# A change to a kernel

A Trainium2 kernel in raw Bass. Each change is traced through the code before it is run; then its result is given, and at the end why.

## The inputs

From the reference program:

~~~python
D_MODEL = 1024
BATCH = 1
SEQ = 1024
DEPTH = 1
MEM_LEN = 256
HEAD_DIM = 64
D_MIX = D_MODEL
W_CONV = D_MIX // 4
W_RWKV = D_MIX // 4
W_GMLP = D_MIX // 4
W_NSA = D_MIX - W_CONV - W_RWKV - W_GMLP
N_CONV_GROUPS = W_CONV // HEAD_DIM
N_RWKV_HEADS = W_RWKV // HEAD_DIM
N_GMLP_HEADS = W_GMLP // HEAD_DIM
N_NSA_HEADS = W_NSA // HEAD_DIM
CONV_WIDTH = 31
LORA_W = 64
LORA_A = 64
LORA_V = 32
LORA_G = 128
RWKV_COLS = 3 * W_RWKV + LORA_W + LORA_A + LORA_G
RWKV_SIZES = (W_RWKV, W_RWKV, W_RWKV, LORA_W, LORA_A, LORA_G)
GMLP_CHUNK = 128
CMP_LEN = 32
CMP_STRIDE = 16
CMP_HIDDEN = 256
SEL_LEN = 64
SEL_TOPN = 16
WINDOW = 512
Q_BLOCK = 128
ROPE_THETA = 10000.0
N_MEM_HEADS = 4
MEM_HEAD_DIM = D_MODEL // N_MEM_HEADS
N_EXPERTS = 16
N_EXPERT_GROUPS = 4
TOP_K = 2
D_EXPERT = 512
ALPHA = (2 * DEPTH) ** 0.25
BETA = (8 * DEPTH) ** -0.25
LN_EPS = 1e-5
RWKV_GN_EPS = 64e-5
NEG = -1e30
D_IN = sum(IN_SIZES)
kernel_name = 'hybrid_conv_rwkv7_gmlp_nsa_moe_deepnorm'
~~~

The reference program's inputs, by name, type and shape:

~~~text
x: float32 [1, 1024, 1024]
mem: float32 [1, 256, 1024]
ln_in_g: float32 [1024]
ln_in_b: float32 [1024]
w_in: float32 [1, 1024, 2700]
w_out: float32 [1, 1024, 1024]
conv_w: float32 [1, 31, 256]
conv_b: float32 [1, 256]
conv_gn_g: float32 [1, 256]
conv_gn_b: float32 [1, 256]
rwkv_mu: float32 [1, 1024]
rwkv_w0: float32 [1, 256]
rwkv_w_up: float32 [1, 64, 256]
rwkv_a0: float32 [1, 256]
rwkv_a_up: float32 [1, 64, 256]
rwkv_g_up: float32 [1, 128, 256]
rwkv_k_k: float32 [1, 256]
rwkv_k_a: float32 [1, 256]
rwkv_r_k: float32 [1, 256]
rwkv_gn_g: float32 [1, 256]
rwkv_gn_b: float32 [1, 256]
rwkv_v_down: float32 [0, 1024, 32]
rwkv_v_mu: float32 [0, 32]
rwkv_v0: float32 [0, 256]
rwkv_v_up: float32 [0, 32, 256]
gmlp_ln_g: float32 [1, 256]
gmlp_ln_b: float32 [1, 256]
gmlp_w_s: float32 [1, 4, 128, 128]
gmlp_b_s: float32 [1, 4, 128]
nsa_pe_k: float32 [1, 32, 64]
nsa_w1_k: float32 [1, 2048, 256]
nsa_w2_k: float32 [1, 256, 64]
nsa_pe_v: float32 [1, 32, 64]
nsa_w1_v: float32 [1, 2048, 256]
nsa_w2_v: float32 [1, 256, 64]
ln1_g: float32 [1, 1024]
ln1_b: float32 [1, 1024]
xa_wq: float32 [1, 1024, 1024]
xa_wk: float32 [1, 1024, 1024]
xa_wv: float32 [1, 1024, 1024]
xa_wo: float32 [1, 1024, 1024]
ln2_g: float32 [1, 1024]
ln2_b: float32 [1, 1024]
router_w: float32 [1024, 16]
router_bias: float32 [16]
moe_w_gate: float32 [1, 16, 1024, 512]
moe_w_up: float32 [1, 16, 1024, 512]
moe_w_down: float32 [1, 16, 512, 1024]
ln3_g: float32 [1, 1024]
ln3_b: float32 [1, 1024]
~~~

## The kernel

This version passes the check below. Parts that the changes do not touch are left out, as marked.

~~~python
from contextlib import ExitStack
import numpy as np
import concourse.bass as bass
from concourse import mybir
F32 = mybir.dt.float32
I32 = mybir.dt.int32
U32 = mybir.dt.uint32
ALU = mybir.AluOpType
ACT = mybir.ActivationFunctionType
AX = mybir.AxisListType.X
P = 128
D = 1024
T = 1024
# ... lines 14 to 16 left out
TAPS = 31
HD = 64
# ... lines 19 to 25 left out
CONV_V, CONV_G, RW_R, RW_K, RW_V, RW_LORA, RW_GD, GM_U, NS_Q, NS_KVC, NS_KSW = 0, 2, 4, 6, 8, 10, 11, 12, 14, 16, 17
# ... lines 27 to 29 left out
    def __init__(self, eng, sem, start=0):
        self.eng, self.sem, self.start, self.count = eng, sem, start, 0
# ... lines 32 to 47 left out
def stage_input(nc, A, sem, sb, ps, M, actT, proj, nat):
    with ExitStack() as ctx:
# ... lines 50 to 67 left out
        nat_done, nat_kept = sem("nat_done"), sem("nat_kept")
# ... lines 69 to 71 left out
        cw = ctx.enter_context(nc.sbuf_tensor("conv_w", [P, 2, TAPS + 1], F32))
        block = ctx.enter_context(nc.Block())
        @block.gpsimd
        def _(pool):
            nc.gpsimd.memset(zero[:, :], 0.0).then_inc(zeroed, 1)
            pool.wait_ge(zeroed, 1)
            for n in range(NTILE):
                pool.dma_start(A["y_dram"][n], zero[:, :]).then_inc(y_zero, 16)
            pool.wait_ge(y_zero, 16 * NTILE)
# ... lines 81 to 98 left out
        def _(dve):
# ... lines 100 to 114 left out
            for n in range(TAPS):
                for c in range(2):
                    acc = proj[:, CONV_V + c, :]
                    tap = conv_in[:, c, n:n + T]
                    if n == 0:
                        last = nc.vector.tensor_scalar(acc, tap, cw[:, c, 0:1], cw[:, c, TAPS:TAPS + 1], ALU.mult, ALU.add)
                    else:
                        last = nc.vector.scalar_tensor_tensor(out=acc, in0=tap, scalar=cw[:, c, n:n + 1], in1=acc,
# ... lines 123 to 186 left out
def stage_nsa(nc, A, sem, ps, M, actT, proj, nat):
    NC = T // 16 - 1
    SCALE = HD ** -0.5
    SEL, WIN, CMP = range(3)
    units = [(i, kind) for i in range(TT) for kind in (SEL, WIN, CMP)]
    NU = len(units)
    def blocks(u):
# ... lines 194 to 200 left out
    NG = len(groups)
    assert NG % 2 == 0
    bank = {SEL: ps[:, 0:2, :].rearrange("p b n -> p (b n)"), WIN: ps[:, 2:4, :].rearrange("p b n -> p (b n)"), CMP: ps[:, 4, :]}
    with ExitStack() as ctx:
        def sb(name, shape):
            return ctx.enter_context(nc.sbuf_tensor(name, shape, F32))
# ... lines 207 to 211 left out
        kcT, vc = sb("k_cmp_T", [HD, NC]), sb("v_cmp", [NC, HD])
# ... lines 213 to 217 left out
        causal, old = masks[:, 0:P], masks[:, P:2 * P]
# ... lines 219 to 226 left out
        w1_in, cst_in, q_out, q_in = sem("w1_in"), [sem(f"nsa_cst{n}") for n in range(4)], sem("q_out"), sem("q_in")
# ... lines 228 to 232 left out
        scored, maxed, exped, p_turned, pv_done, o_used = (sem(n) for n in "scored maxed exped p_turned pv_done o_used".split())
        kept = [sem("pT_kept_dve"), sem("pT_kept_act")]
        o_turned, o_kept = sem("o_turned"), sem("o_kept")
        rope_tiles = [NS_Q, NS_Q + 1, NS_KSW]
        block = ctx.enter_context(nc.Block())
# ... lines 238 to 285 left out
        def _(dve):
# ... lines 287 to 290 left out
            for half in range(2):
                nc.vector.tensor_tensor(blk[:, 16 * half:16 * half + 16, :], by16[:, :, half:half + NC],
                                        pe_kv[:, 16 * half:16 * half + 16].unsqueeze(2).to_broadcast([P, 16, NC]),
                                        ALU.add).then_inc(blk_ready, 1)
            dve.wait_ge(cst_in[1], 16)
            for n in range(6):
# ... lines 297 to 304 left out
                nc.vector.tensor_tensor(y, rope_tmp[:, 0, :], rope_tmp[:, 1, :], ALU.add).then_inc(rope_done, 1)
# ... lines 306 to 308 left out
            nc.vector.tensor_copy(vc[:, :], ps[0:NC, 5, 0:HD]).then_inc(cmp_ready, 1)
            dve.sem_inc(o_used, 1)
            dve.wait_ge(gates_ready, 1)
            def row_max(u, h):
                i, kind = units[u]
                n = blocks(u)[1] * P if kind != CMP else NC
                dve.wait_ge(scored, h * NU + u + 1)
                nc.vector.tensor_reduce(small[:, 0, u:u + 1], bank[kind][:, 0:n], AX, ALU.max).then_inc(neg_chain, 1)
# ... lines 317 to 319 left out
            def finish(u, h):
# ... lines 321 to 329 left out
                src = ps[:, 7, 0:HD]
# ... lines 331 to 352 left out
            for c in range(2):
                dve.wait_ge(o_turned, c + 1)
                nc.vector.tensor_copy(proj[:, NS_Q + c, :], ps[:, 2 * c:2 * c + 2, :].rearrange("p b n -> p (b n)")).then_inc(o_kept, 1)
        @block.tensor
        def _(pe):
            pe.wait_ge(cst_in[0], 16)
# ... lines 359 to 373 left out
            pe.wait_ge(cst_in[3], 16)
# ... lines 375 to 384 left out
            def scores(u, h):
# ... lines 386 to 389 left out
                at = slice(i * P, i * P + P)
# ... lines 391 to 406 left out
                mm.then_inc(scored, 1)
# ... lines 408 to 452 left out
def stage_gmlp(nc, A, sem, ps, M, actT, proj, nat):
    with ExitStack() as ctx:
        def sb(name, shape):
            return ctx.enter_context(nc.sbuf_tensor(name, shape, F32))
# ... lines 457 to 463 left out
        chain, cst_in = sem("gmlp_dve"), [sem(f"gmlp_cst{n}") for n in range(4)]
# ... lines 465 to 467 left out
        block = ctx.enter_context(nc.Block())
# ... lines 469 to 471 left out
        def _(sp):
            sp.dma_start(gb[:, :, :], A["gmlp_ln"]).then_inc(cst_in[0], 16)
            sp.dma_start(wsT[:, :, :], A["gmlp_wT"]).then_inc(cst_in[1], 16)
            sp.dma_start(bs[:, :, :], A["gmlp_bs"]).then_inc(cst_in[2], 16)
            sp.dma_start(vec[:, :, :], A["conv_gn"]).then_inc(cst_in[3], 16)
        @block.gpsimd
        def _(pool):
            pool.wait_ge(cst_in[1], 16)
            nc.gpsimd.affine_select(out=wsT[:, :, :], in_=wsT[:, :, :], pattern=[[0, NH], [1, P]], compare_op=ALU.is_ge,
                                    fill=0.0, base=0, channel_multiplier=-1).then_inc(w_ready, 1)
        @block.scalar
        def _(act):
# ... lines 484 to 492 left out
            act.wait_ge(cst_in[3], 16)
# ... lines 494 to 498 left out
        def _(dve):
# ... lines 500 to 506 left out
            for t in range(TT):
                last = nc.vector.tensor_scalar(nat[:, t, 0:256], nat[:, t, 0:256], mv[:, t, 0:1], mv[:, t, 3:4],
# ... lines 509 to 511 left out
            dve.wait_ge(cst_in[0], 16)
            v = nat[:, :, 0:256]
            link(nc.vector.tensor_tensor(v, v, gb[:, 0:1, :].to_broadcast([P, TT, 256]), ALU.mult))
            nc.vector.tensor_tensor(v, v, gb[:, 1:2, :].to_broadcast([P, TT, 256]), ALU.add).then_inc(v_ready, 1)
# ... lines 516 to 520 left out
            dve.wait_ge(cst_in[2], 16)
# ... lines 522 to 546 left out
def stage_out(nc, A, sem, ps, M, tag, lhs, w_dram, ln_dram, res_dram, y_dram, actT):
    with ExitStack() as ctx:
        def sb(name, shape):
            return ctx.enter_context(nc.sbuf_tensor(tag + name, shape, F32))
# ... lines 551 to 561 left out
        block = ctx.enter_context(nc.Block())
        @block.sync
        def _(sp):
            for n in range(2):
                sp.dma_start(w[:, :, n * HALF:(n + 1) * HALF], w_dram[:, :, n * HALF:(n + 1) * HALF]).then_inc(w_in[n], 16)
            sp.dma_start(gb[:, :, :], ln_dram).then_inc(gb_in, 16)
            for t in range(TT):
                if t >= 2:
                    sp.wait_ge(summed, t - 1)
                sp.dma_start(res[:, t % 2, :], res_dram[t]).then_inc(res_in[t % 2], 16)
        @block.scalar
        def _(act):
            def keep(t):
                act.wait_ge(turned, t + 1)
                nc.scalar.copy(actT[:, :, t * P:(t + 1) * P],
# ... lines 577 to 588 left out
        def _(dve):
            link = Chain(dve, chain)
            dve.wait_ge(gb_in, 16)
            for t in range(TT):
# ... lines 593 to 595 left out
                nc.vector.scalar_tensor_tensor(out=z[:, j, :], in0=res[:, j, :], scalar=ALPHA,
                                               in1=ps[:, 2 * j:2 * j + 2, :].rearrange("p b n -> p (b n)"),
                                               op0=ALU.mult, op1=ALU.add).then_inc(summed, 1)
# ... lines 599 to 604 left out
        def _(pe):
            def turn(t):
# ... lines 607 to 609 left out
                for k in range(KT):
                    tr = nc.tensor.transpose(ps[:, 4 + 2 * (t % 2) + k // 4, (k % 4) * P:(k % 4 + 1) * P],
                                             yb[:, t % 2, k * P:(k + 1) * P], M.ident)
# ... lines 613 to 626 left out
def stage_rwkv(nc, A, sem, ps, M, actT, proj):
    C = 64
    NCH = T // C
    LEVELS = 6
    DECAY = -float(np.exp(-0.5))
    with ExitStack() as ctx:
        def sb(name, shape):
            return ctx.enter_context(nc.sbuf_tensor("rk_" + name, shape, F32))
# ... lines 635 to 639 left out
        cm = sb("cmask", [P, 5, 2, C])
        i2 = sb("i2", [P, C])
        lw, cum, ag, tmp = sb("lw", [P, 2, T]), sb("cum", [P, 2, T]), sb("a", [P, 2, T]), sb("tmp", [P, 2, T])
        reset = sb("reset", [P, T])
        w_end = sb("w_end", [P, 2, NCH])
        AR = actT[:, 0:4, :].rearrange("p (q x) t -> p q x t", x=2)
        Bt, Kt = actT[:, 4:6, :], actT[:, 6:8, :]
        R, K, V = proj[:, RW_R:RW_R + 2, :], proj[:, RW_K:RW_K + 2, :], proj[:, RW_V:RW_V + 2, :]
        lora, gd = proj[:, RW_LORA, :], proj[:, RW_GD, :]
        gate, bonus = proj[:, CONV_G:CONV_G + 2, :], proj[:, NS_KVC:NS_KVC + 2, :]
        kk = Bt
        i2_in, set_chain, o_kept = s("i2_in"), s("set_chain"), s("o_kept")
        cst_in, chain = [s(f"cst{n}") for n in range(4)], s("dve")
# ... lines 653 to 655 left out
        with nc.Block() as block:
            @block.sync
            def _(sp):
                for n, (dst, name) in enumerate(((vec[:, :, 0:7], "rk_vec"), (mu[:, :], "rk_mu"), (up[:, :, :], "rk_up"),
                                                 (cm[:, :, :, :], "rk_masks"))):
                    sp.dma_start(dst, A[name]).then_inc(cst_in[n], 16)
            @block.scalar
            def _(act):
                act.dma_start(i2[:, :], A["rk_i2"]).then_inc(i2_in, 16)
# ... lines 665 to 667 left out
                act.wait_ge(cst_in[0], 16)
                for n, (dst, col) in enumerate(((lw, 0), (ag, 1))):
                    for c in range(2):
                        act.wait_ge(up_done, 2 * n + c + 1)
                        src = ps[:, 4 * n + 2 * c:4 * n + 2 * c + 2, :].rearrange("p b n -> p (b n)")
                        nc.scalar.activation(dst[:, c, :], src, ACT.Sigmoid, bias=vec[:, c, col:col + 1]).then_inc(up_kept, 1)
                for c in range(2):
                    act.wait_ge(gate_done, c + 1)
                    nc.scalar.copy(gate[:, c, :], ps[:, 2 * c:2 * c + 2, :].rearrange("p b n -> p (b n)")).then_inc(gate_kept, 1)
# ... lines 677 to 680 left out
                nc.scalar.activation(tmp[:, :, :], cum[:, :, :], ACT.Exp).then_inc(exp_ready, 1)
                act.wait_ge(exp_ready, 1)
                nc.scalar.activation(cum[:, :, :], cum[:, :, :], ACT.Exp, scale=-1.0).then_inc(exp_ready, 1)
                nc.scalar.activation(lw[:, :, :], lw[:, :, :], ACT.Exp).then_inc(exp_ready, 1)
            @block.tensor
            def _(pe):
                pe.wait_ge(cst_in[2], 16)
# ... lines 688 to 714 left out
            def _(dve):
                link = Chain(dve, chain)
                tt = nc.vector.tensor_tensor
                dve.wait_ge(cst_in[1], 16)
                for n in (6, 0, 2, 4):
# ... lines 720 to 722 left out
                    for c in range(2):
                        last = nc.vector.scalar_tensor_tensor(out=y[:, c, :], in0=tmp[:, c, :], scalar=mu[:, n + c:n + c + 1],
                                                              in1=y[:, c, :], op0=ALU.mult, op1=ALU.add)
                    link(last)
                    if n == 6:
                        dve.sem_inc(shifted, 1)
                dve.wait_ge(cst_in[0], 16)
                link(nc.vector.tensor_scalar(vec[:, :, 7:8], vec[:, :, 3:4], -1.0, 1.0, ALU.mult, ALU.add))
                for c in range(2):
                    last = nc.vector.tensor_scalar(kk[:, c, :], K[:, c, :], vec[:, c, 2:3], None, ALU.mult)
                link(last)
                tt(tmp[:, :, :], kk, kk, ALU.mult).then_inc(sq_ready, 1)
                dve.wait_ge(norm_ready, 1)
                link(nc.vector.tensor_scalar(tmp[:, :, :], tmp[:, :, :], 1e-12, None, ALU.max))
                link(nc.vector.reciprocal(tmp[:, :, :], tmp[:, :, :]))
                link(tt(kk, kk, tmp[:, :, :], ALU.mult))
                dve.wait_ge(up_kept, 4)
                for c in range(2):
                    last = nc.vector.tensor_scalar(tmp[:, c, :], ag[:, c, :], vec[:, c, 3:4], vec[:, c, 7:8], ALU.mult, ALU.add)
                link(last)
                link(tt(K, K, tmp[:, :, :], ALU.mult))
                for c in range(2):
                    last = nc.vector.scalar_tensor_tensor(out=bonus[:, c, :], in0=R[:, c, :], scalar=vec[:, c, 4:5],
                                                          in1=K[:, c, :], op0=ALU.mult, op1=ALU.mult)
                last.then_inc(bonus_in, 1)
                nc.vector.memset(reset[:, :], 1.0).then_inc(set_chain, 1)
                dve.wait_ge(set_chain, 1)
                link(nc.vector.memset(reset[:, :].rearrange("p (c t) -> p c t", t=C)[:, :, 0:1], 0.0))
                link(nc.vector.tensor_scalar(lw[:, :, :], lw[:, :, :], DECAY, None, ALU.mult))
                for c in range(2):
                    last = nc.vector.tensor_tensor_scan(cum[:, c, :], reset[:, :], lw[:, c, :], 0.0, ALU.mult, ALU.add)
                link(last)
                tt(lw[:, :, :], cum[:, :, :], lw[:, :, :], ALU.subtract).then_inc(cum_ready, 1)
                link(tt(ag[:, :, :], kk, ag[:, :, :], ALU.mult))
                dve.wait_ge(bonus_sum, 1)
                link(nc.vector.scalar_tensor_tensor(out=bonus, in0=ps[:, 0:4, :].rearrange("p (c b) n -> p c (b n)", c=2),
                                                    scalar=float(HD), in1=V, op0=ALU.mult, op1=ALU.mult))
                dve.wait_ge(exp_ready, 3)
                tt(AR[:, :, 1, :], R, tmp[:, :, :], ALU.mult)
                nc.vector.tensor_copy(w_end[:, :, :], tmp[:, :, C - 1:T:C])
                tt(Kt, K, cum[:, :, :], ALU.mult)
# ... lines 764 to 778 stand in the diff
        names = "bd scored masked nat nat_kept ak ak_kept yprod yadd sqd sq_kept sqT_kept g1 g1_turned g1T_kept u u_kept o m s_kept".split()
# ... lines 780 to 908 stand in the diff
            @block.scalar
            def _(act):
                for n in range(4):
                    act.wait_ge(gn[2], n + 1)
                    nc.scalar.activation(tmp[:, n % 2, 0:HALF], ps[:, n % 2, :], ACT.Sqrt, bias=M.gn_eps).then_inc(gn[3], 1)
            @block.tensor
            def _(pe):
                for n in range(4):
                    x = OT[:, n // 2, n % 2 * HALF:n % 2 * HALF + HALF]
                    if n >= 2:
                        pe.wait_ge(gn[3], n - 1)
                    nc.tensor.matmul(ps[:, n % 2, :], M.mean64, x, start=True, stop=True).then_inc(gn[0], 1)
                    pe.wait_ge(gn[1], n + 1)
                    nc.tensor.matmul(ps[:, n % 2, :], M.mean64, tmp[:, n % 2, HALF:T], start=True, stop=True).then_inc(gn[2], 1)
            @block.vector
            def _(dve):
                link = Chain(dve, post)
                for n in range(4):
                    q, cols = n // 2, slice(n % 2 * HALF, n % 2 * HALF + HALF)
                    x = OT[:, q, cols]
                    group_norm(nc, dve, link, x, ps[:, n % 2, :], tmp[:, n % 2, :].rearrange("p (a b) -> p a b", a=2), *gn[:4], n + 1)
                    link(nc.vector.tensor_scalar(x, x, vec[:, q, 5:6], vec[:, q, 6:7], ALU.mult, ALU.add))
                    link(nc.vector.tensor_tensor(x, x, bonus[:, q, cols], ALU.add))
                    link(nc.vector.tensor_tensor(x, x, gate[:, q, cols], ALU.mult))
def stage_memory(nc, A, sem, ps, M, actT, oT):
    ML = 256
    MH = 256
    SCALE = MH ** -0.5
    with ExitStack() as ctx:
        def sb(name, shape):
            return ctx.enter_context(nc.sbuf_tensor("xa_" + name, shape, F32))
        def s(name):
            return sem("xa_" + name)
        memT = sb("memT", [P, KT, ML])
        wq, wk, wv = sb("wq", [P, 2, KT, P]), sb("wk", [P, 2, KT, P]), sb("wv", [P, KT, MH])
# ... lines 944 to 948 left out
        scored, max_chain, maxed, exped, inv_chain, scaled, turned, turned_kept, o_done, o_kept = (
            s(n) for n in "scored max_chain maxed exped inv_chain scaled turned turned_kept o_done o_kept".split())
        block = ctx.enter_context(nc.Block())
        @block.sync
        def _(sp):
            sp.dma_start(memT[:, :, :], A["memT"]).then_inc(mem_in, 16)
            def load(h):
                for dst, name, landed in ((wk, "xa_wk", wk_in), (wq, "xa_wq", wq_in)):
                    sp.dma_start(dst[:, :, :, :].rearrange("p c k n -> p (c k n)"),
                                 A[name][bass.ds(h, 1), :, :].rearrange("o p n -> p (o n)")).then_inc(landed, 16)
                sp.dma_start(wv[:, :, :].rearrange("p k n -> p (k n)"),
                             A["xa_wv"][bass.ds(h, 1), :, :].rearrange("o p n -> p (o n)")).then_inc(wv_in, 16)
            load(0)
            with sp.Fori(1, NH) as h:
                sp.wait_ge(q_done, 2 * h)
                sp.wait_ge(v_done, h)
                load(h)
        @block.scalar
        def _(act):
            with act.Fori(0, NH) as h:
                act.wait_ge(k_done, h + 1)
                nc.scalar.copy(kT[:, :, :].rearrange("p c n -> p (c n)"), ps[:, 6, :]).then_inc(k_kept, 1)
                act.wait_ge(q_done, 2 * h + 1)
                nc.scalar.copy(qT[:, 0, :], ps[:, 0:2, :].rearrange("p b n -> p (b n)")).then_inc(q_kept, 1)
                for t in range(TT):
# ... lines 974 to 978 left out
                    if t:
                        act.wait_ge(o_done, h * TT + t)
                        nc.scalar.copy(oT[:, bass.ds(2 * h, 2), (t - 1) * P:t * P],
                                       ps[:, 4 + (t - 1) % 2, 0:2 * P].rearrange("p (c n) -> p c n", c=2)).then_inc(o_kept, 1)
                act.wait_ge(o_done, (h + 1) * TT)
                nc.scalar.copy(oT[:, bass.ds(2 * h, 2), (TT - 1) * P:T],
                               ps[:, 4 + (TT - 1) % 2, 0:2 * P].rearrange("p (c n) -> p c n", c=2)).then_inc(o_kept, 1)
        @block.vector
        def _(dve):
            def row_max(t, h):
                dve.wait_ge(scored, h * TT + t + 1)
# ... lines 990 to 992 left out
            with dve.Fori(0, NH) as h:
# ... lines 994 to 1008 left out
        def _(pe):
            pe.wait_ge(mem_in, 16)
            def scores(t, h):
# ... lines 1012 to 1015 left out
                mm.then_inc(scored, 1)
            def weigh(t, h):
                pe.wait_ge(scaled, h * TT + t + 1)
                for m in range(2):
                    tr = nc.tensor.transpose(ps[:, 2 + t % 2, m * P:(m + 1) * P], probs[:, t % 2, m * P:(m + 1) * P], M.ident)
                tr.then_inc(turned, 1)
                if t >= 2:
                    pe.wait_ge(o_kept, h * TT + t - 1)
# ... lines 1024 to 1029 left out
            with pe.Fori(0, NH) as h:
# ... lines 1031 to 1056 left out
                pe.wait_ge(o_kept, h * TT + TT)
def stage_route(nc, A, sem, ps, M, actT, slots, gates, bounds):
    NE, NG, EG = 16, 4, 4
    with ExitStack() as ctx:
        def sb(name, shape, dt=F32):
            return ctx.enter_context(nc.sbuf_tensor("rt_" + name, shape, dt))
# ... lines 1063 to 1072 left out
        pair = sb("pair", [P, 6, TT, NG])
# ... lines 1074 to 1079 left out
        w_in, cst_in, tok_in = s("w_in"), s("cst_in"), s("tok_in")
# ... lines 1081 to 1083 left out
        block = ctx.enter_context(nc.Block())
        @block.sync
        def _(sp):
            sp.dma_start(w[:, :, :], A["router_w"]).then_inc(w_in, 16)
            sp.dma_start(cst[:, :], A["route_cst"]).then_inc(cst_in, 16)
            sp.dma_start(tok[:, :], A["token_no"]).then_inc(tok_in, 16)
            sp.wait_ge(zeroed, 1)
            sp.dma_start(A["slot_token"].rearrange("(p n) o -> p (n o)", p=P), zero[:, :]).then_inc(list_zero, 16)
            sp.wait_ge(list_zero, 16)
        @block.gpsimd
        def _(pool):
            nc.gpsimd.memset(zero[:, :], 0).then_inc(zeroed, 1)
            pool.wait_ge(routed, 1)
            pool.wait_ge(list_zero, 16)
            pool.wait_ge(tok_in, 16)
            for n in range(2):
                for t in range(TT):
                    pool.indirect_dma_start(A["slot_token"], bass.IndirectOffsetOnAxis(ap=slots[:, n, t:t + 1], axis=0),
                                            tok[:, t:t + 1], None).then_inc(listed, 16)
            pool.wait_ge(listed, 16 * 2 * TT)
        @block.scalar
        def _(act):
            act.wait_ge(e_in, 1)
            nc.scalar.activation(prob[:, :, :], prob[:, :, :], ACT.Exp).then_inc(expd, 1)
        @block.tensor
        def _(pe):
            pe.wait_ge(w_in, 16)
            for t in range(TT):
                for k in range(KT):
                    mm = nc.tensor.matmul(ps[:, 0, t * NE:(t + 1) * NE], actT[:, k, t * P:(t + 1) * P], w[:, k, :],
                                          start=k == 0, stop=k == KT - 1)
            mm.then_inc(logit, 1)
            pe.wait_ge(mine, 1)
            rhs = tmp[:, :, :].rearrange("p t e -> p (t e)")
            nc.tensor.matmul(ps[:, 1, 0:P], upper, rhs, start=True, stop=True)
            nc.tensor.matmul(ps[:, 2, 0:P], ones, rhs, start=True, stop=True).then_inc(counted, 1)
        @block.vector
        def _(dve):
# ... lines 1122 to 1133 left out
            dve.wait_ge(cst_in, 16)
# ... lines 1135 to 1145 left out
            for n, (a, b) in enumerate(pairs):
                last = tt(pair[:, n], g[:, :, :, a], g[:, :, :, b], ALU.add)
# ... lines 1148 to 1167 left out
            for n in range(2):
                last = tt(gates[:, n, :], r8[:, 2 + n], r8[:, 5], ALU.mult)
            link(last)
            tt(tmp[:, :, :], one1[:, :, :], one2[:, :, :], ALU.add).then_inc(mine, 1)
# ... lines 1172 to 1193 left out
def stage_experts(nc, A, sem, ps, M, bounds):
    FT = 4
    NE = 16
    with ExitStack() as ctx:
        def sb(name, shape, dt=F32):
            return ctx.enter_context(nc.sbuf_tensor("ex_" + name, shape, dt))
# ... lines 1200 to 1212 left out
        block = ctx.enter_context(nc.Block())
# ... lines 1214 to 1216 left out
        def _(sp):
            def load(e, j):
                for dst, name, landed in ((wg, "moe_wg", wg_in), (wu, "moe_wu", wu_in), (wd, "moe_wd", wd_in)):
                    sp.dma_start(dst[:, j, :, :].rearrange("p k n -> p (k n)"),
                                 A[name][bass.ds(e, 1), :, :].rearrange("o p n -> p (o n)")).then_inc(landed[j], 16)
            for j in range(2):
                load(j, j)
            with sp.Fori(1, NE // 2) as i:
                for j in range(2):
                    sp.wait_ge(w_used[j], i)
                    load(2 * i + j, j)
        @block.gpsimd
        def _(pool):
            def gather(n):
                pool.dma_start(idx[:, :], A["slot_token"][bass.ds(n * P, P), :]).then_inc(idx_in, 16)
                pool.wait_ge(idx_in, 16 * n + 16)
                pool.sem_inc(gathering, 1)
                pool.indirect_dma_start(xg[:, :], None, A["x2_dram"].rearrange("t p d -> (t p) d"),
                                        bass.IndirectOffsetOnAxis(ap=idx[:, :], axis=0)).then_inc(x_in, 16)
            gather(0)
            with pool.Fori(1, tiles_of(pool) + 1) as n:
                pool.wait_ge(turned, n)
                gather(n)
                pool.wait_ge(x_in, 16 * n + 16)
        @block.scalar
        def _(act):
            tiles = tiles_of(act)
            act.wait_ge(turned, 1)
            nc.scalar.copy(xT[:, :, :].rearrange("p k n -> p (k n)"), ps[:, 0:2, :].rearrange("p b n -> p (b n)")).then_inc(x_kept, 1)
            with act.Fori(0, tiles) as n:
# ... lines 1247 to 1250 left out
                nc.scalar.copy(xT[:, :, :].rearrange("p k n -> p (k n)"), ps[:, 0:2, :].rearrange("p b n -> p (b n)")).then_inc(x_kept, 1)
                act.wait_ge(y_kept, n + 1)
                act.dma_start(A["y_dram"][bass.ds(n, 1), :, :].rearrange("o p d -> p (o d)"), y[:, :]).then_inc(y_out, 16)
# ... lines 1254 to 1301 left out
def stage_combine(nc, A, sem, ps, M, slots, gates):
    with ExitStack() as ctx:
        def sb(name, shape):
            return ctx.enter_context(nc.sbuf_tensor("cb_" + name, shape, F32))
# ... lines 1306 to 1311 left out
        block = ctx.enter_context(nc.Block())
        @block.sync
        def _(sp):
            sp.dma_start(gb[:, :, :], A["ln3"]).then_inc(gb_in, 16)
            for t in range(TT):
                if t >= 2:
                    sp.wait_ge(ln_done, t - 1)
                sp.dma_start(x2[:, t % 2, :], A["x2_dram"][t]).then_inc(x_in[t % 2], 16)
        @block.gpsimd
        def _(pool):
            rows = A["y_dram"].rearrange("n p d -> (n p) d")
            for t in range(TT):
                if t >= 2:
                    pool.wait_ge(ln_done, t - 1)
                for n, (y, landed) in enumerate(((ya, a_in), (yb, b_in))):
                    pool.indirect_dma_start(y[:, t % 2, :], None, rows,
                                            bass.IndirectOffsetOnAxis(ap=slots[:, n, t:t + 1], axis=0)).then_inc(landed[t % 2], 16)
        @block.scalar
        def _(act):
            for t in range(TT):
                act.wait_ge(var_ready, t + 1)
                nc.scalar.activation(stat[:, t % 2, 14:15], stat[:, t % 2, 13:14], ACT.Sqrt, bias=M.ln_eps).then_inc(std_ready, 1)
                act.wait_ge(ln_done, t + 1)
                act.dma_start(A["out"][t], o[:, t % 2, :]).then_inc(o_out[t % 2], 16)
            for j in range(2):
                act.wait_ge(o_out[j], 16 * (TT // 2))
# ... lines 1338 to 1352 left out
def build(nc, A):
    with ExitStack() as ctx:
        def sb(name, shape, dt=F32):
            return ctx.enter_context(nc.sbuf_tensor(name, shape, dt))
# ... lines 1357 to 1372 left out
        ps = ctx.enter_context(nc.psum_tensor("ps", [P, 8, HALF], F32))
        M.const = sb("consts", [P, CONST_W])
        M.ident = M.const[:, 0:P]
        M.ln_eps = M.const[:, 128:129]
        M.gn_eps = M.const[:, 129:130]
        M.mean64 = M.const[:, 130:130 + P]
        actT = sb("actT", [P, KT, T])
        with ExitStack() as mix:
            proj = mix.enter_context(nc.sbuf_tensor("proj", [P, NPT, T], F32))
            nat = mix.enter_context(nc.sbuf_tensor("nat", [P, TT, NNAT], F32))
# ... lines 1383 to 1436 left out
def kernel(**inputs):
    import concourse.bacc as _bacc
    from concourse.bass_utils import run_bass_kernel_spmd as _run
    I = {k: np.asarray(v) for k, v in inputs.items()}
    sizes = (256, 256, 256, 256, 256, 64, 64, 128, 256, 256, 256, 64, 64, 64, 64, 64, 64, 12)
    names = "val gate r k v wd ad gd u cv q kc vc ks vs kw vw gl".split()
    at = dict(zip(names, np.cumsum((0,) + sizes[:-1])))
# ... lines 1444 to 1499 left out
~~~

## The check

Each version is built for the chip and then run in the instruction-level simulator with its race detector on. The run must end, and the outputs must be finite and agree with the reference within bounds. A version can fail by a data race, a semaphore race, a deadlock, NaN or inf, wrong values, a read of memory that it has not written, or a refusal by the build. The simulator fills memory that was never written with NaN and refuses most reads of bytes that still belong to an earlier tile.

## Change 1, to the kernel above

~~~diff
--- before.py
+++ after.py
@@ -764,15 +764,17 @@
                 link(nc.vector.scalar_tensor_tensor(out=AR[:, :, 0, :], in0=kk, scalar=-1.0, in1=lw[:, :, :],
                                                     op0=ALU.mult, op1=ALU.mult))
                 link(tt(Bt, ag[:, :, :], cum[:, :, :], ALU.mult))
-        bd4 = sb("bd4", [P, 4, 2, P])
-        X, XT = sb("X", [P, 2, P]), sb("XT", [P, 2, P])
-        akT = sb("akT", [P, 2, P])
-        rT = sb("rT", [P, 2, 2, C])
-        bkn = sb("bkn", [P, 2, 2, P])
-        vn = sb("vn", [P, 2, P])
-        vc = sb("vc", [P, 2, C])
-        Y = sb("Y", [P, 2, P])
-        g1, g1T = sb("g1", [P, 2, P]), sb("g1T", [P, 2, P])
+        spare = cum[:, :, :].rearrange("p q t -> p (q t)")
+        bd4 = sb("bd4", [P, 4, 2, 2, P])
+        X, XT = sb("X", [P, 2, 2, P]), sb("XT", [P, 2, 2, 2, P])
+        akT = spare[:, 0:4 * P].rearrange("p (x q c) -> p x q c", x=2, q=2)
+        g1 = spare[:, 4 * P:8 * P].rearrange("p (x q c) -> p x q c", x=2, q=2)
+        g1T = spare[:, 8 * P:12 * P].rearrange("p (x q c) -> p x q c", x=2, q=2)
+        rT = ag[:, :, 0:8 * C].rearrange("p r (n x q c) -> p r n x q c", n=2, x=2, q=2)
+        bkn = sb("bkn", [P, 2, 2, 2, 2, P])
+        vn = lw[:, :, 0:4 * P].rearrange("p r (x q c) -> p r x q c", x=2, q=2)
+        vc = lw[:, :, 4 * P:4 * P + 4 * C].rearrange("p r (x q c) -> p r x q c", x=2, q=2)
+        Y = sb("Y", [P, 2, 2, 2, P])
         U, Ubd = sb("U", [P, 2, C]), sb("Ubd", [P, 2, P])
         S, Sbd = sb("S", [P, 2, C]), sb("Sbd", [P, 2, P])
         low, upp, upi, blocks = cm[:, 0], cm[:, 1], cm[:, 2], cm[:, 3]
@@ -780,129 +782,206 @@
         bd_r, scored, masked, natd, nat_kept, akd, ak_kept, yprod, yadd, sqd, sq_kept, sqT_kept, g1_r, g1_turned, g1T_kept, u_d, u_kept, o_d, m_d, s_kept = (s(n) for n in names)
         loop_chain = s("loop_chain")
         OT = R
+        NPAIR = NCH // 2
+        def steps(eng, pair):
+            pair(0, 0, True, False)
+            with eng.Fori(0, NPAIR // 2 - 1) as i:
+                pair(2 * i + 1, 1, True, True)
+                pair(2 * i + 2, 0, True, True)
+            pair(NPAIR - 1, 1, True, True)
+            pair(NPAIR, 0, False, True)
+        def flat(x):
+            return x.rearrange("p x q c -> p (x q) c")
         def two(x):
-            return x.unsqueeze(2).to_broadcast([P, 2, 2, C])
+            return x.unsqueeze(2).to_broadcast([P, x.shape[1], 2, C])
         def bdv(x):
-            return x.rearrange("p q (b c) -> p q b c", b=2)
-        def msk(m):
-            return m.unsqueeze(1).to_broadcast([P, 2, 2, C])
+            return x.rearrange("p n (b c) -> p n b c", b=2)
+        def msk(m, n=4):
+            return m.unsqueeze(1).to_broadcast([P, n, 2, C])
         def psv(bank, width, at=0):
-            return ps[:, bank, at:at + 2 * width].rearrange("p (q c) -> p q c", q=2)
+            return ps[:, bank, at:at + 4 * width].rearrange("p (n c) -> p n c", n=4)
+        def state_ps(n):
+            return ps[:, 7, n * P:(n + 1) * P].rearrange("p (q c) -> p q c", q=2)
         with nc.Block() as block:
+            @block.gpsimd
+            def _(pool):
+                def spread(n):
+                    for x in range(2):
+                        at = bass.ds((2 * n + x) * C, C)
+                        for m, src in enumerate((AR[:, :, 0, at], Bt[:, :, at], Kt[:, :, at], V[:, :, at])):
+                            nc.gpsimd.tensor_tensor(bdv(bd4[:, m, x]), two(src), msk(blocks, 2), ALU.mult).then_inc(bd_r, 1)
+                pool.wait_ge(cst_in[3], 16)
+                spread(0)
+                with pool.Fori(1, NPAIR) as n:
+                    pool.wait_ge(natd, n)
+                    spread(n)
             @block.vector
             def _(dve):
                 tt = nc.vector.tensor_tensor
+                def answers(n, r, x):
+                    ch = 2 * n + x
+                    dve.wait_ge(u_d, ch + 1)
+                    tt(U[:, :, :], state_ps(0), Y[:, r, x, :, C:P], ALU.add).then_inc(u_kept, 1)
+                    dve.wait_ge(u_kept, 2 * ch + 1)
+                    tt(bdv(Ubd[:, :, :]), two(U[:, :, :]), msk(blocks, 2), ALU.mult).then_inc(u_kept, 1)
+                def advance(n, x):
+                    ch = 2 * n + x
+                    dve.wait_ge(m_d, ch + 1)
+                    tt(S[:, :, :], S[:, :, :], state_ps(2), ALU.add).then_inc(loop_chain, 1)
+                    nc.vector.tensor_copy(OT[:, :, bass.ds(ch * C, C)], state_ps(1)).then_inc(o_kept, 1)
+                    dve.wait_ge(loop_chain, ch + 1)
+                    tt(S[:, :, :], S[:, :, :], w_end[:, :, bass.ds(ch, 1)].to_broadcast([P, 2, C]), ALU.mult).then_inc(s_kept, 1)
+                    dve.wait_ge(s_kept, 2 * ch + 2)
+                    tt(bdv(Sbd[:, :, :]), two(S[:, :, :]), msk(blocks, 2), ALU.mult).then_inc(s_kept, 1)
+                def pair(n, r, fresh, old):
+                    def level(j):
+                        if fresh:
+                            if j < LEVELS - 1:
+                                dve.wait_ge(sqd, n * (LEVELS - 1) + j + 1)
+                                nc.vector.tensor_copy(flat(XT[:, (j + 1) % 2]), psv(1, P)).then_inc(sqT_kept, 1)
+                            dve.wait_ge(yprod, n * LEVELS + j + 1)
+                            y = flat(Y[:, r])
+                            tt(y, y, psv(6, P), ALU.add).then_inc(yadd, 1)
+                    if fresh:
+                        dve.wait_ge(scored, n + 1)
+                        tt(bdv(flat(X[:, :, :, :])), two(psv(0, C)), msk(low), ALU.mult)
+                        p1, p2 = (psv(b, P).rearrange("p n (h c) -> p n h c", h=2) for b in (1, 2))
+                        tt(bdv(flat(XT[:, 0])), two(p1[:, :, 0, :]), msk(upp), ALU.mult)
+                        tt(bdv(flat(akT)), two(p2[:, :, 0, :]), msk(upp), ALU.mult).then_inc(masked, 1)
+                        for m, p in enumerate((p1, p2)):
+                            tt(flat(rT[:, r, m]), p[:, :, 1, :], upi[:, 0:1, :].to_broadcast([P, 4, C]), ALU.mult).then_inc(masked, 1)
+                    if old:
+                        answers(n - 1, 1 - r, 0)
+                    if fresh:
+                        dve.wait_ge(akd, n + 1)
+                        nc.vector.tensor_copy(flat(Y[:, r])[:, :, C:P], psv(3, C)).then_inc(ak_kept, 1)
+                    level(0)
+                    level(1)
+                    if old:
+                        advance(n - 1, 0)
+                    level(2)
+                    if old:
+                        answers(n - 1, 1 - r, 1)
+                    level(3)
+                    level(4)
+                    if old:
+                        advance(n - 1, 1)
+                    level(5)
+                    if fresh:
+                        dve.wait_ge(yadd, (n + 1) * LEVELS)
+                        tt(bdv(flat(g1)), two(flat(Y[:, r])[:, :, 0:C]), msk(blocks), ALU.mult).then_inc(g1_r, 1)
                 dve.wait_ge(cst_in[3], 16)
                 nc.vector.memset(S[:, :, :], 0.0)
                 nc.vector.memset(Sbd[:, :, :], 0.0).then_inc(s_kept, 1)
-                with dve.Fori(0, NCH) as c:
-                    at = bass.ds(c * C, C)
-                    for n, src in enumerate((AR[:, :, 0, at], Bt[:, :, at], Kt[:, :, at], V[:, :, at])):
-                        tt(bdv(bd4[:, n]), two(src), msk(blocks), ALU.mult).then_inc(bd_r, 1)
-                    dve.wait_ge(scored, c + 1)
-                    tt(bdv(X[:, :, :]), two(psv(0, C)), msk(low), ALU.mult)
-                    p1, p2 = (psv(b, P).rearrange("p q (x c) -> p q x c", x=2) for b in (1, 2))
-                    tt(bdv(XT[:, :, :]), two(p1[:, :, 0, :]), msk(upp), ALU.mult)
-                    tt(bdv(akT[:, :, :]), two(p2[:, :, 0, :]), msk(upp), ALU.mult).then_inc(masked, 1)
-                    for n, p in enumerate((p1, p2)):
-                        tt(rT[:, n], p[:, :, 1, :], upi[:, 0:1, :].to_broadcast([P, 2, C]), ALU.mult).then_inc(masked, 1)
-                    dve.wait_ge(akd, c + 1)
-                    nc.vector.tensor_copy(Y[:, :, C:P], psv(6, C)).then_inc(ak_kept, 1)
-                    for j in range(LEVELS):
-                        dve.wait_ge(yprod, c * LEVELS + j + 1)
-                        tt(Y[:, :, :], Y[:, :, :], psv(6, P), ALU.add).then_inc(yadd, 1)
-                        if j < LEVELS - 1:
-                            dve.wait_ge(sqd, c * (LEVELS - 1) + j + 1)
-                            nc.vector.tensor_copy(XT[:, :, :], psv(1, P)).then_inc(sqT_kept, 1)
-                    dve.wait_ge(yadd, (c + 1) * LEVELS)
-                    tt(bdv(g1[:, :, :]), two(Y[:, :, 0:C]), msk(blocks), ALU.mult).then_inc(g1_r, 1)
-                    dve.wait_ge(u_d, c + 1)
-                    tt(U[:, :, :], psv(7, C), Y[:, :, C:P], ALU.add).then_inc(u_kept, 1)
-                    dve.wait_ge(u_kept, 2 * c + 1)
-                    tt(bdv(Ubd[:, :, :]), two(U[:, :, :]), msk(blocks), ALU.mult).then_inc(u_kept, 1)
-                    dve.wait_ge(m_d, c + 1)
-                    tt(S[:, :, :], S[:, :, :], psv(5, C), ALU.add).then_inc(loop_chain, 1)
-                    dve.wait_ge(loop_chain, c + 1)
-                    tt(S[:, :, :], S[:, :, :], w_end[:, :, bass.ds(c, 1)].to_broadcast([P, 2, C]), ALU.mult).then_inc(s_kept, 1)
-                    dve.wait_ge(s_kept, 2 * c + 2)
-                    tt(bdv(Sbd[:, :, :]), two(S[:, :, :]), msk(blocks), ALU.mult).then_inc(s_kept, 1)
-                    dve.wait_ge(o_d, c + 1)
-                    nc.vector.tensor_copy(OT[:, :, at], psv(3, C)).then_inc(o_kept, 1)
+                steps(dve, pair)
             @block.scalar
             def _(act):
+                def pair(n, r, fresh, old):
+                    if not fresh:
+                        return
+                    act.wait_ge(natd, n + 1)
+                    nc.scalar.copy(flat(vc[:, r]), psv(3, C))
+                    nc.scalar.copy(flat(Y[:, r])[:, :, 0:C], psv(3, C, 4 * C)).then_inc(nat_kept, 1)
+                    nc.scalar.copy(vn[:, r].rearrange("p x q c -> p (x q c)"), ps[:, 6, :]).then_inc(nat_kept, 1)
+                    for m in range(2):
+                        nc.scalar.copy(bkn[:, r, m].rearrange("p x q c -> p (x q c)"), ps[:, 4 + m, :]).then_inc(nat_kept, 1)
+                    for j in range(LEVELS - 1):
+                        act.wait_ge(sqd, n * (LEVELS - 1) + j + 1)
+                        nc.scalar.copy(X[:, :, :, :].rearrange("p x q c -> p (x q c)"), ps[:, 0, :]).then_inc(sq_kept, 1)
+                    act.wait_ge(g1_turned, n + 1)
+                    nc.scalar.copy(g1T.rearrange("p x q c -> p (x q c)"), ps[:, 2, :]).then_inc(g1T_kept, 1)
                 act.wait_ge(i2_in, 16)
-                with act.Fori(0, NCH) as c:
-                    act.wait_ge(natd, c + 1)
-                    nc.scalar.copy(vc[:, :, :], psv(3, C))
-                    nc.scalar.copy(Y[:, :, 0:C], psv(3, C, 2 * C)).then_inc(nat_kept, 1)
-                    nc.scalar.copy(bkn[:, :, :, :].rearrange("p n q c -> p (n q c)"), ps[:, 4, :]).then_inc(nat_kept, 1)
-                    nc.scalar.copy(vn[:, :, :].rearrange("p q c -> p (q c)"), ps[:, 5, 0:2 * P]).then_inc(nat_kept, 1)
-                    for j in range(LEVELS - 1):
-                        act.wait_ge(sqd, c * (LEVELS - 1) + j + 1)
-                        nc.scalar.copy(X[:, :, :].rearrange("p q c -> p (q c)"), ps[:, 0, 0:2 * P]).then_inc(sq_kept, 1)
-                    act.wait_ge(g1_turned, c + 1)
-                    nc.scalar.copy(g1T[:, :, :].rearrange("p q c -> p (q c)"), ps[:, 2, 0:2 * P]).then_inc(g1T_kept, 1)
+                steps(act, pair)
             @block.tensor
             def _(pe):
                 def mm(out, lhsT, rhs, first=True, last=True):
                     return nc.tensor.matmul(out, lhsT, rhs, start=first, stop=last)
+                both = [(x, q) for x in range(2) for q in range(2)]
+                def state_answers(n, x):
+                    ch = 2 * n + x
+                    if x == 0:
+                        pe.wait_ge(g1T_kept, n + 1)
+                    pe.wait_ge(s_kept, 2 * ch + 1)
+                    pe.wait_ge(o_kept, ch)
+                    for q in range(2):
+                        last = mm(state_ps(0)[:, q], g1T[:, x, q, :], S[:, q, :])
+                    last.then_inc(u_d, 1)
+                def outputs(n, r, x):
+                    ch = 2 * n + x
+                    at = bass.ds(ch * C, C)
+                    pe.wait_ge(nat_kept, 4 * n + 4)
+                    pe.wait_ge(u_kept, 2 * ch + 2)
+                    for q in range(2):
+                        mm(state_ps(2)[:, q], bkn[:, r, 1, x, q, :], vc[:, r, x, q, :], True, False)
+                        last = mm(state_ps(2)[:, q], bkn[:, r, 0, x, q, :], U[:, q, :], False, True)
+                    for q in range(2):
+                        mm(state_ps(1)[:, q], Sbd[:, q, :], AR[:, q, 1, at], True, False)
+                        mm(state_ps(1)[:, q], vn[:, r, x, q, :], rT[:, r, 1, x, q, :], False, False)
+                        last = mm(state_ps(1)[:, q], Ubd[:, q, :], rT[:, r, 0, x, q, :], False, True)
+                    last.then_inc(m_d, 1)
+                def pair(n, r, fresh, old):
+                    def level(j):
+                        if not fresh:
+                            return
+                        if j:
+                            pe.wait_ge(yadd, n * LEVELS + j)
+                            pe.wait_ge(sqT_kept, n * (LEVELS - 1) + j)
+                            pe.wait_ge(sq_kept, n * (LEVELS - 1) + j)
+                        if j < LEVELS - 1:
+                            for x, q in both:
+                                mm(psv(0, P)[:, 2 * x + q], XT[:, j % 2, x, q, :], X[:, x, q, :])
+                                last = mm(psv(1, P)[:, 2 * x + q], X[:, x, q, :], XT[:, j % 2, x, q, :])
+                            last.then_inc(sqd, 1)
+                        for x, q in both:
+                            last = mm(psv(6, P)[:, 2 * x + q], XT[:, j % 2, x, q, :], Y[:, r, x, q, :])
+                        last.then_inc(yprod, 1)
+                    if fresh:
+                        at = [bass.ds((2 * n + x) * C, C) for x in range(2)]
+                        pe.wait_ge(bd_r, 8 * n + 8)
+                        for x, q in both:
+                            mm(psv(0, C)[:, 2 * x + q], bd4[:, 0, x, q, :], Bt[:, q, at[x]])
+                            mm(psv(1, P)[:, 2 * x + q], bd4[:, 1, x, q, :], AR[:, q, :, at[x]])
+                        if old:
+                            pe.wait_ge(g1T_kept, n)
+                        for x, q in both:
+                            last = mm(psv(2, P)[:, 2 * x + q], bd4[:, 2, x, q, :], AR[:, q, :, at[x]])
+                        last.then_inc(scored, 1)
+                        for x, q in both:
+                            mm(psv(3, C)[:, 2 * x + q], bd4[:, 3, x, q, :], i2[:, :])
+                            mm(psv(3, C, 4 * C)[:, 2 * x + q], bd4[:, 0, x, q, :], i2[:, :])
+                            for m, bank in ((1, 4), (2, 5), (3, 6)):
+                                last = nc.tensor.transpose(ps[:, bank, (2 * x + q) * P:(2 * x + q + 1) * P], bd4[:, m, x, q, :], M.ident)
+                        last.then_inc(natd, 1)
+                    if old:
+                        state_answers(n - 1, 0)
+                    if fresh:
+                        pe.wait_ge(masked, 3 * n + 1)
+                        pe.wait_ge(nat_kept, 4 * n + 1)
+                        for x, q in both:
+                            last = mm(psv(3, C)[:, 2 * x + q], akT[:, x, q, :], vc[:, r, x, q, :])
+                        last.then_inc(akd, 1)
+                        pe.wait_ge(nat_kept, 4 * n + 2)
+                        pe.wait_ge(ak_kept, n + 1)
+                        pe.wait_ge(masked, 3 * n + 3)
+                    level(0)
+                    if old:
+                        outputs(n - 1, 1 - r, 0)
+                    level(1)
+                    level(2)
+                    if old:
+                        state_answers(n - 1, 1)
+                    level(3)
+                    if old:
+                        outputs(n - 1, 1 - r, 1)
+                    level(4)
+                    level(5)
+                    if fresh:
+                        pe.wait_ge(g1_r, n + 1)
+                        for x, q in both:
+                            last = nc.tensor.transpose(ps[:, 2, (2 * x + q) * P:(2 * x + q + 1) * P], g1[:, x, q, :], M.ident)
+                        last.then_inc(g1_turned, 1)
                 pe.wait_ge(i2_in, 16)
-                with pe.Fori(0, NCH) as c:
-                    at = bass.ds(c * C, C)
-                    ar = [AR[:, q, :, at] for q in range(2)]
-                    pe.wait_ge(bd_r, 4 * c + 4)
-                    for q in range(2):
-                        mm(psv(0, C)[:, q], bd4[:, 0, q, :], Bt[:, q, at])
-                        mm(psv(1, P)[:, q], bd4[:, 1, q, :], ar[q])
-                        last = mm(psv(2, P)[:, q], bd4[:, 2, q, :], ar[q])
-                    last.then_inc(scored, 1)
-                    for q in range(2):
-                        mm(psv(3, C)[:, q], bd4[:, 3, q, :], i2[:, :])
-                        mm(psv(3, C, 2 * C)[:, q], bd4[:, 0, q, :], i2[:, :])
-                        for n in range(2):
-                            nc.tensor.transpose(ps[:, 4, (2 * n + q) * P:(2 * n + q + 1) * P], bd4[:, 1 + n, q, :], M.ident)
-                        last = nc.tensor.transpose(ps[:, 5, q * P:(q + 1) * P], bd4[:, 3, q, :], M.ident)
-                    last.then_inc(natd, 1)
-                    pe.wait_ge(masked, 3 * c + 1)
-                    pe.wait_ge(nat_kept, 3 * c + 1)
-                    for q in range(2):
-                        last = mm(psv(6, C)[:, q], akT[:, q, :], vc[:, q, :])
-                    last.then_inc(akd, 1)
-                    pe.wait_ge(ak_kept, c + 1)
-                    pe.wait_ge(masked, 3 * c + 3)
-                    for j in range(LEVELS):
-                        if j:
-                            pe.wait_ge(yadd, c * LEVELS + j)
-                            pe.wait_ge(sqT_kept, c * (LEVELS - 1) + j)
-                            pe.wait_ge(sq_kept, c * (LEVELS - 1) + j)
-                        for q in range(2):
-                            last = mm(psv(6, P)[:, q], XT[:, q, :], Y[:, q, :])
-                        last.then_inc(yprod, 1)
-                        if j < LEVELS - 1:
-                            for q in range(2):
-                                mm(psv(0, P)[:, q], XT[:, q, :], X[:, q, :])
-                                last = mm(psv(1, P)[:, q], X[:, q, :], XT[:, q, :])
-                            last.then_inc(sqd, 1)
-                    pe.wait_ge(g1_r, c + 1)
-                    for q in range(2):
-                        last = nc.tensor.transpose(ps[:, 2, q * P:(q + 1) * P], g1[:, q, :], M.ident)
-                    last.then_inc(g1_turned, 1)
-                    pe.wait_ge(g1T_kept, c + 1)
-                    pe.wait_ge(s_kept, 2 * c + 1)
-                    for q in range(2):
-                        last = mm(psv(7, C)[:, q], g1T[:, q, :], S[:, q, :])
-                    last.then_inc(u_d, 1)
-                    pe.wait_ge(nat_kept, 3 * c + 3)
-                    pe.wait_ge(u_kept, 2 * c + 2)
-                    for q in range(2):
-                        mm(psv(3, C)[:, q], Sbd[:, q, :], AR[:, q, 1, at], True, False)
-                        mm(psv(3, C)[:, q], vn[:, q, :], rT[:, 1, q, :], False, False)
-                        last = mm(psv(3, C)[:, q], Ubd[:, q, :], rT[:, 0, q, :], False, True)
-                    last.then_inc(o_d, 1)
-                    for q in range(2):
-                        mm(psv(5, C)[:, q], bkn[:, 1, q, :], vc[:, q, :], True, False)
-                        last = mm(psv(5, C)[:, q], bkn[:, 0, q, :], U[:, q, :], False, True)
-                    last.then_inc(m_d, 1)
+                steps(pe, pair)
         gn = [s(n) for n in "gn_mean gn_sq gn_var gn_std gn_out".split()]
         post = s("gn_post")
         with nc.Block() as block:
~~~

### Trace

1. The hunks, in order.
 - Allocations: `bd4`, `X`, `XT`, `bkn`, `Y` grow for two chunks (axis x) and, for some, two parities (axis r). `akT`, `g1`, `g1T` become views of `cum`, `rT` of `ag`, and `vn`, `vc` of `lw`.
 - Helpers: `steps`, `flat`, `two`, `msk`, `psv`, `state_ps`. The last uses bank 7.
 - GpSimd: `spread` now builds `bd4`, incrementing `bd_r` and waiting on `natd`.
 - Vector: masks, `answers`, `advance` and `level`. `nat_kept` goes to 4 per pair, `masked` stays at 3, and `o_d` is dropped.
 - Scalar: copies from banks 3, 6, 4, 5, 0 and 2.
 - Tensor: a pair body interleaved with the previous pair's state work, waiting on `o_kept`.

2. Loops. `NCH` = 16, so `NPAIR` = 8. `steps` runs pair 0, then i = 0, 1, 2 gives pairs 1 to 6, then pair 7 with r=1, then drain pair 8 with r=0 and `1 - r` = 1. Parities alternate 0,1,0,1 and the drain reads parity 1, where pair 7 wrote. GpSimd covers 0 and 1..7.

3. Views. `spare` has 2048 floats and 12*128 = 1536 are used, in disjoint thirds. `rT` takes 512 columns of `ag` (n, x, q of 2, times 64). `vn` takes 0:512 of `lw` and `vc` takes 512:768. Are the old contents still needed? The last printed reads of `cum`, `ag` and `lw` are the `Bt`, `Kt` and `AR` products in the preceding `nc.Block()`. The post block uses `tmp`, `bonus`, `gate`, `vec` and `OT`, none aliased here.

4. Space: bd4 +4096, X +1024, XT +3072, bkn +6144, Y +3072, less 5632 for removed tiles, is +11776 bytes per partition. The widths of `proj` and `nat` are in left-out lines, so the total cannot be formed. With about 18 columns in `proj` an estimate lies near 190 KiB, under the roughly 208 KiB the Trainium skill's SBUF page gives as usable.

5. Operand shapes. `bdv(bd4[:, m, x])`, `two(src)` and `msk(blocks, 2)` are all [128,2,2,64]. GpSimd touches only SBUF. Masks use [128,4,2,64], and `psv(1, P)` fills exactly 512 floats. Each Vector instruction has at most one PSUM input, for instance `state_ps(0)` beside `Y`. `state_ps(2)` ends at column 384 of bank 7. These operands are legal.

6. `bd4` is single buffered. Does `spread(n)` overwrite it early? `pool.wait_ge(natd, n)` needs pair n-1's last transpose, the final reader of `bd4`; matmuls complete in program order. The increments are 8 per pair, and `pe.wait_ge(bd_r, 8 * n + 8)` asks for all: 8, 16, ..., 64. This reuse is ordered.

7. Banks 0, 1, 2 at the start of pair n. Bank 0 was last read by the level-4 copy to `X`; level 5 of pair n-1 waited `sq_kept` at 5(n-1)+5. Bank 1 is covered the same way by `sqT_kept`. Bank 2 held the `g1` transposes, and `pe.wait_ge(g1T_kept, n)` stands before the write. Within the pair, level 0 writes banks 0 and 1 only after `masked` 3n+3, the last mask read.

8. Banks 3 to 6. Bank 3's readers in pair n-1 are the Scalar copies and the `ak_kept` copy, and the Tensor queue waited `nat_kept` 4(n-1)+1 and `ak_kept` n. Bank 6: `g1_r` n follows Vector's last `yadd`. Within a pair, level 0's overwrite of bank 6 waits `nat_kept` 4n+2, which is the `vn` copy.
 Suspicion: banks 4 and 5 are rewritten by pair n's transposes before `outputs(n - 1, ...)`, the only place that waits `nat_kept` 4n. Are the `bkn` copies done? Scalar is strict FIFO and issues `g1T` and every `X` copy after the `bkn` copies. The wait on `g1T_kept` n before the bank 2 matmuls therefore covers them. For n=1, `old` is True, so the wait is present.

9. Bank 7. Chunk ch writes region 0 and signals `u_d`; Vector reads it and raises `u_kept` to 2ch+2. `outputs` waits 2ch+2, then writes regions 2 and 1. `m_d` sits on the last matmul, after which Vector reads both and increments `o_kept`. The next `state_answers` waits `o_kept` at ch. Chunk 0 waits 0, chunk 1 waits 1, chunk 15 waits 15. No concurrent access remains. Accumulation: each `first` matmul clears bits over the whole bank, per the Trainium skill's PSUM page, yet each group finishes before another opens, and completed data is untouched.

10. State counts. The memset takes `s_kept` to 1 and each chunk adds 2, so `2 * ch + 1` is met after advance ch-1. Inside `advance`, `2 * ch + 2` is the first increment of its own chunk. `loop_chain` ch+1 and `u_kept` 2ch+1 match. Vector's rewrite of `S` and `Sbd` follows `m_d`, after all Tensor reads.

11. Parity buffers. Scalar writes `Y[r]`, `vc[r]`, `vn[r]`, `bkn[r]` for pair n after `natd` n+1. The last readers from pair n-2 are `answers` and `outputs` run during pair n-1. `outputs(n-2, r, 1)` waited `u_kept`, so Vector's `Y` reads were done, and it precedes `natd` n+1 in Tensor order. `rT[r]` is rewritten after `scored` n+1, also later.

12. `XT` parity: level j reads slot j%2 while Vector writes (j+1)%2 after `sqd`. The earlier readers of that slot belong to level j-1 and precede `sqd` j+1 in Tensor order. Moving squares ahead of the `Y` product is safe, since that product reads `XT[j%2]` and `Y`, never `X`. Level 5 reads slot 1, which level 4 filled. The next pair's write to slot 0 waits `scored`. `akT`, `g1` and `g1T` are single copies: `state_answers(n-1, 1)` reads the old `g1T` between levels 2 and 3, while Scalar rewrites it after `g1_turned` n+1, later in Tensor order.

13. Same-engine reads on Vector, which the Trainium skill says DRAIN does not protect: `Ubd` from `U` waits `u_kept`; `S` waits `loop_chain`; `Sbd` waits `s_kept`; `g1` waits `yadd` (n+1)*6; successive `Y` adds go round through `yprod`. All carry a semaphore.

14. Deadlock, a middle pair n. Tensor: scores, `natd`, `state_answers` 0, `akd`, level 0, `outputs` 0, levels 1 and 2, `state_answers` 1, level 3, `outputs` 1, levels 4 and 5. Vector: masks, answers 0, `ak` copy, levels 0 and 1, advance 0, level 2, answers 1, levels 3 and 4, advance 1, level 5, `g1`. Level 2's Tensor wait needs `yadd` of level 1, before advance 0; `state_answers` 1 needs advance 0, which needs only `outputs` 0, already issued. `outputs` 1 needs answers 1, which needs `u_d`, already issued. Level 4 needs level 3. No cycle. In the drain, Scalar returns at once and Tensor and Vector run only state work.

15. Values. Chunk order stays serial through `S`; outputs use `Sbd` before advance, as in the old order. `OT` writes go to `R`, which this block does not read; `w_end` is indexed by ch. The values of the seed of `Y` (now bank 3 halves) and of the six levels are unchanged.

16. Forecast: no fault was met. The riskiest new access is the transposes into banks 4 and 5 ahead of the `nat_kept` 4n wait; `pe.wait_ge(g1T_kept, n)` with Scalar's FIFO closes it. The residual doubt is the unformed SBUF total. The version should pass.

Verdict before the run: it passes the check (chance of passing: 86 in 100).

### Result

The version passed the check.

## Why change 1 passed

A near version failed with a data race:

~~~text
RaceCondition: Single-core race (core 0)
WRITE(rk_XT) without proper synchronization with prior op READ(rk_XT) which is PE instruction #1507, but this WRITE is only synchronized with PE instructions through #1506.
Prior Instruction I-3507 :  PE Matmult out=[dt.float32@ps_set+3072:[[4096, 128], [1, 128]]] in=[dt.float32@rk_Y_set:[[1024, 128], [1, 128]], dt.float32@rk_XT_set:[[512, 128], [1, 128]]] start_tensor_calc=True stop_tensor_calc=True tile_size=(128, 128) tile_position=(0, 0) 
Current Instruction I-2980 : DVE TensorCopy wait:S[rk_sqd]>=1 out=[dt.float32@rk_XT_set:[[512, 128], [1, 512]]] in=[dt.float32@ps_set+512:[[4096, 128], [1, 512]]]  update:S[rk_sqT_kept]++1
~~~

From that version to this one:

~~~diff
--- before.py
+++ after.py
@@ -767,5 +767,5 @@
         spare = cum[:, :, :].rearrange("p q t -> p (q t)")
         bd4 = sb("bd4", [P, 4, 2, 2, P])
-        X, XT = sb("X", [P, 2, 2, P]), sb("XT", [P, 2, 2, P])
+        X, XT = sb("X", [P, 2, 2, P]), sb("XT", [P, 2, 2, 2, P])
         akT = spare[:, 0:4 * P].rearrange("p (x q c) -> p x q c", x=2, q=2)
         g1 = spare[:, 4 * P:8 * P].rearrange("p (x q c) -> p x q c", x=2, q=2)
@@ -839,5 +839,5 @@
                             if j < LEVELS - 1:
                                 dve.wait_ge(sqd, n * (LEVELS - 1) + j + 1)
-                                nc.vector.tensor_copy(flat(XT[:, :, :, :]), psv(1, P)).then_inc(sqT_kept, 1)
+                                nc.vector.tensor_copy(flat(XT[:, (j + 1) % 2]), psv(1, P)).then_inc(sqT_kept, 1)
                             dve.wait_ge(yprod, n * LEVELS + j + 1)
                             y = flat(Y[:, r])
@@ -847,5 +847,5 @@
                         tt(bdv(flat(X[:, :, :, :])), two(psv(0, C)), msk(low), ALU.mult)
                         p1, p2 = (psv(b, P).rearrange("p n (h c) -> p n h c", h=2) for b in (1, 2))
-                        tt(bdv(flat(XT[:, :, :, :])), two(p1[:, :, 0, :]), msk(upp), ALU.mult)
+                        tt(bdv(flat(XT[:, 0])), two(p1[:, :, 0, :]), msk(upp), ALU.mult)
                         tt(bdv(flat(akT)), two(p2[:, :, 0, :]), msk(upp), ALU.mult).then_inc(masked, 1)
                         for m, p in enumerate((p1, p2)):
@@ -930,9 +930,9 @@
                         if j < LEVELS - 1:
                             for x, q in both:
-                                mm(psv(0, P)[:, 2 * x + q], XT[:, x, q, :], X[:, x, q, :])
-                                last = mm(psv(1, P)[:, 2 * x + q], X[:, x, q, :], XT[:, x, q, :])
+                                mm(psv(0, P)[:, 2 * x + q], XT[:, j % 2, x, q, :], X[:, x, q, :])
+                                last = mm(psv(1, P)[:, 2 * x + q], X[:, x, q, :], XT[:, j % 2, x, q, :])
                             last.then_inc(sqd, 1)
                         for x, q in both:
-                            last = mm(psv(6, P)[:, 2 * x + q], XT[:, x, q, :], Y[:, r, x, q, :])
+                            last = mm(psv(6, P)[:, 2 * x + q], XT[:, j % 2, x, q, :], Y[:, r, x, q, :])
                         last.then_inc(yprod, 1)
                     if fresh:
~~~

The tight place is the level loop. The change puts the squares ahead of the Y product, and `last.then_inc(sqd, 1)` sits on the last square. Vector waits `dve.wait_ge(sqd, n * (LEVELS - 1) + j + 1)` and then stores the new transpose, while Tensor may still be running the four Y products that read `XT`. `sqd` says nothing about them.

Two slots keep this right: `XT` is `[P, 2, 2, 2, P]`, Vector writes `XT[:, (j + 1) % 2]` and all level-j matmuls read `XT[:, j % 2, ...]`. The slot being written was last read at level j-1 (for level 0, at level 5 of the pair before, if there is one), whose Y products precede level j's `sqd` in Tensor order; matmuls complete in program order by the Trainium skill's TensorE page. The pair's first `XT` goes to slot 0, which level 0 reads.

The near version had one slot. Its message shows the copy, waiting `S[rk_sqd]>=1`, writing `rk_XT` against PE #1507, which reads `rk_Y_set` and `rk_XT_set` into `ps_set+3072`, that is bank 6: the first Y product of level 0. Synchronization reached only #1506, likely the square that carries `sqd`. The rule comes from the message: a wait orders only instructions up to the one that increments. `X` needs no second slot, since the Y product does not read it.

On a chip. No chip run of this version is shown, and a pass in the simulator leaves that open.

The trace in hindsight. The forecast was right. Step 12 decided it: it placed Vector's write in slot `(j + 1) % 2` and the earlier readers at level j-1, before the `sqd` increment, which is the hazard the near version ran into. Step 16 ranked the bank 4 and 5 transposes as riskier, but step 12 had already closed the `XT` risk. The counts recompute: 11776 bytes, 8 `bd_r` and 4 `nat_kept` per pair.

Step 4's "near 190 KiB" was a guess on left-out widths; the pass settles that the build finds room. It also settles, for the simulator, that Scalar's order covers the `bkn` copies in step 8.

To carry over. When a semaphore increment moves ahead of other matmuls of the same level, list what those later matmuls still read; a buffer that the waiter overwrites needs a second slot or a later increment.
